# A change to a kernel

A Trainium2 kernel in raw Bass. Each change is traced through the code before it is run; then its result is given, and at the end why.

## The inputs

From the reference program:

~~~python
D_MODEL = 1024
BATCH = 1
SEQ = 512
DEPTH = 1
EPS = 1e-6
ROPE_THETA = 10000.0
NEG_INF = -1e30
SWA_HEADS = 8
SWA_KV_HEADS = 2
SWA_GROUP = SWA_HEADS // SWA_KV_HEADS
SWA_HEAD_DIM = 64
SWA_WINDOW = 128
SWA_BLOCK = 128
MLA_HEADS = 8
MLA_Q_RANK = 256
MLA_KV_RANK = 128
MLA_NOPE_DIM = 64
MLA_ROPE_DIM = 32
MLA_V_DIM = 64
MLA_QK_DIM = MLA_NOPE_DIM + MLA_ROPE_DIM
MLA_Q_BLOCK = 128
SWA_WIDTH = SWA_HEADS * SWA_HEAD_DIM
MLA_WIDTH = MLA_HEADS * MLA_V_DIM
MIX_WIDTH = SWA_WIDTH + MLA_WIDTH
IN_SIZES = (SWA_HEADS * SWA_HEAD_DIM,
            SWA_KV_HEADS * SWA_HEAD_DIM,
            SWA_KV_HEADS * SWA_HEAD_DIM,
            MLA_Q_RANK,
            MLA_KV_RANK,
            MLA_ROPE_DIM)
IN_WIDTH = int(sum(IN_SIZES))
IN_SPLITS = tuple(int(v) for v in np.cumsum(IN_SIZES)[:-1])
PEER_HEADS = 8
PEER_N_KEYS = 128
PEER_EXPERTS = PEER_N_KEYS * PEER_N_KEYS
PEER_QUERY_DIM = 256
PEER_HALF_DIM = PEER_QUERY_DIM // 2
PEER_TOPK = 16
PEER_TOKEN_BLOCK = 128
def setup_inputs(seed=0):
    out = dict(first_inputs(seed))
    for name, value in second_inputs(seed + 1).items():
        if name != "x":
            out[name + "_2"] = value
    return out
def setup_inputs(seed=0):
    import zlib
    import numpy as np
    out = dict(_drawn_inputs(seed))
    spreads = {}
    factors = {'b_ada': 2.761,
     'swa_sink': 8.0,
     'mla_q_norm': 8.0,
     'mla_kv_norm': 4.559,
     'out_norm_swa': 11.55,
     'out_norm_mla': 4.627,
     'final_norm': 2.718,
     'q_norm_g_2': 8.0,
     'k_norm_g_2': 8.0,
     'pool_b_2': 6.041,
     'pool_scale_2': 10.798,
     'norm2_g_2': 5.328}
    for name, (base, spread) in spreads.items():
        noise = np.random.default_rng([zlib.crc32(name.encode()), seed]).standard_normal(out[name].shape)
        drawn = base * np.exp(spread * noise) if base else spread * noise
        out[name] = __import__('jax').numpy.asarray(drawn.astype(out[name].dtype))
    for name, factor in factors.items():
        out[name] = (out[name] * factor).astype(out[name].dtype)
    return out
~~~

## The kernel

This version passes the check below. Parts that the changes do not touch are left out, as marked.

~~~python
from contextlib import ExitStack
import concourse.bass as bass
import numpy as np
from concourse import mybir
F32 = mybir.dt.float32
F32R = mybir.dt.float32r
U32 = mybir.dt.uint32
ALU = mybir.AluOpType
ACT = mybir.ActivationFunctionType
AX_X = mybir.AxisListType.X
P = 128
TOK = 512
TT = TOK // P
D = 1024
KD = D // P
EPS = 1e-6
# ... lines 17 to 19 left out
HD = 64
# ... lines 21 to 28 left out
NKEYS = 128
# ... lines 30 to 38 left out
def keep_awake(pe, bank, ones, n):
    for _ in range(n):
        pe.matmul(bank[:, 0:P], ones, ones, start=True, stop=True)
class Stream:
    def __init__(self, nc, tag, ring, items, last_block):
        self.R, self.Q = 4, 2
        self.last_block = last_block
        self.raw, self.hi, self.lo = ring
        self.landed = [nc.alloc_semaphore(f"{tag}_landed{i}") for i in range(self.R)]
        self.hi_ready = nc.alloc_semaphore(tag + "_hi_ready")
        self.lo_ready = nc.alloc_semaphore(tag + "_lo_ready")
        self.projected = nc.alloc_semaphore(tag + "_projected")
# ... lines 51 to 56 left out
        for n, (kind, _, _) in enumerate(items):
# ... lines 58 to 71 left out
    def loads(self, sp, first=0, last=None):
        for n in range(first, len(self.items) if last is None else last):
            kind, src, width = self.items[n]
            if n >= self.R:
                self.wait_free(sp, n - self.R)
            sp.dma_start(self.raw[:, n % self.R, 0:width], src).then_inc(self.landed[n % self.R], 16)
# ... lines 78 to 86 left out
    def split_lo(self, dve, s):
        if s >= len(self.where):
            return
        n = self.where[s]
        w = self.items[n][2]
        dve.wait_ge(self.hi_ready, s + 1)
        dve.tensor_tensor(self.lo[:, s % self.Q, 0:w], self.raw[:, n % self.R, 0:w],
                          self.hi[:, s % self.Q, 0:w].bitcast(F32), ALU.subtract).then_inc(self.lo_ready, 1)
    def weights(self, s, lo, hi):
        return self.hi[:, s % self.Q, lo:hi], self.lo[:, s % self.Q, lo:hi]
class Ahead:
    def __init__(self, nc, tag, ring, blocks):
        self.raw, self.hi, self.lo = ring
        self.blocks = blocks
        self.landed = [nc.alloc_semaphore(f"{tag}_landed{e}") for e in range(4)]
        self.hi_ready, self.lo_ready = nc.alloc_semaphore(tag + "_hi_ready"), nc.alloc_semaphore(tag + "_lo_ready")
        self.halves = 0
# ... lines 104 to 111 left out
    def split_lo(self, dve, e):
        self.halves += 1
        dve.wait_ge(self.hi_ready, self.halves)
        dve.tensor_tensor(self.lo[:, e, :], self.raw[:, e, :], self.hi[:, e, :].bitcast(F32), ALU.subtract).then_inc(self.lo_ready, 1)
class Third:
    def __init__(self, nc, tag, ring, s, n, landed, landings, projected, used, halves=(0, 1)):
        self.raw, self.hi, self.lo = ring
        self.halves = halves
        self.s, self.n, self.landed, self.landings, self.projected, self.used = s, n, landed, landings, projected, used
        self.half_used, self.half_hi, self.half_lo = [nc.alloc_semaphore(f"{tag}_third_{x}") for x in ("used", "hi", "lo")]
    def act(self, act, half, hi_ready):
        a = slice(self.halves[half] * TOK, self.halves[half] * TOK + TOK)
        if half == 0:
            act.wait_ge(self.landed, self.landings)
            act.wait_ge(self.half_used, 1)
        else:
            act.wait_ge(self.projected, self.used)
        act.activation(self.hi[:, self.s % 2, a], self.raw[:, self.n % 4, a], ACT.Copy).then_inc(hi_ready if half else self.half_hi, 1)
    def dve(self, dve, half, hi_ready, lo_ready):
        a = slice(self.halves[half] * TOK, self.halves[half] * TOK + TOK)
        if half == 0:
            dve.wait_ge(self.half_hi, 1)
        else:
            dve.wait_ge(hi_ready, self.s + 1)
        dve.tensor_tensor(self.lo[:, self.s % 2, a], self.raw[:, self.n % 4, a], self.hi[:, self.s % 2, a].bitcast(F32),
                          ALU.subtract).then_inc(lo_ready if half else self.half_lo, 1)
# ... lines 138 to 153 left out
        mm = three_pass(pe, out, w_hi, w_lo, x_hi[:, k, :], x_lo[:, k, :], k == 0, k == nk - 1)
# ... lines 155 to 167 left out
class Norms:
    def __init__(self, ctx, nc, tag, bank, sq=None, rstd=None):
        self.sq = sq if sq is not None else ctx.enter_context(nc.sbuf_tensor(tag + "_sq", [P, 2, TOK], F32))
        self.rstd = rstd if rstd is not None else ctx.enter_context(nc.sbuf_tensor(tag + "_rstd", [P, 2, TOK], F32))
        self.bank = bank
        self.sq_ready = nc.alloc_semaphore(tag + "_sq_ready")
        self.summed = nc.alloc_semaphore(tag + "_summed")
        self.inv_ready = nc.alloc_semaphore(tag + "_inv_ready")
        self.rstd_ready = nc.alloc_semaphore(tag + "_rstd_ready")
        self.mean_ready = nc.alloc_semaphore(tag + "_mean_ready")
    def squares(self, act, first, sources, ready=None):
        for n, src in enumerate(sources, first):
            if n >= 2:
                act.wait_ge(self.summed, n - 1)
            if ready is not None:
                act.wait_ge(ready, n - first + 1)
            act.activation(self.sq[:, n % 2, :], src, ACT.Square).then_inc(self.sq_ready, 1)
    def sums(self, pe, ones, group, first, count):
        if group:
            pe.wait_ge(self.mean_ready, group)
        for n in range(first, first + count):
            pe.wait_ge(self.sq_ready, n + 1)
            pe.matmul(self.bank, ones, self.sq[:, n % 2, :], start=(n == first),
                      stop=(n == first + count - 1)).then_inc(self.summed, 1)
# ... lines 192 to 199 left out
    def load_root(self, act, ones):
        act.activation(self.sq[:, 1, 0:1], ones[:, 0:1], ACT.Sqrt)
    def inverse(self, dve, group, upto, width):
        r = self.rstd[:, group % 2, :]
        if upto:
            dve.wait_ge(self.summed, upto)
        dve.tensor_scalar(r, self.bank, 1.0 / width, EPS, ALU.mult, ALU.add).then_inc(self.mean_ready, 1)
        dve.wait_ge(self.mean_ready, group + 1)
        dve.reciprocal(r, r).then_inc(self.inv_ready, 1)
    def root(self, act, group):
        r = self.rstd[:, group % 2, :]
        act.wait_ge(self.inv_ready, group + 1)
        act.activation(r, r, ACT.Sqrt).then_inc(self.rstd_ready, 1)
class TokenNorm:
    def __init__(self, ctx, nc, tag, columns, bank, sq, wide, eps=EPS):
        self.columns, self.bank, self.sq, self.wide, self.eps = columns, bank, sq, wide, eps
        self.r = ctx.enter_context(nc.sbuf_tensor(tag + "_r", [P, TT], F32))
        sem = lambda n: nc.alloc_semaphore(tag + "_" + n)
        self.squared, self.added, self.summed, self.step = sem("squared"), sem("acc"), sem("summed"), sem("step")
        self.rooted, self.spread_done = sem("rooted"), sem("spread")
    def square(self, act, n, src, ready, value, scale=1.0):
        if n >= 2:
            act.wait_ge(self.added, n - 1)
        if ready is not None:
            act.wait_ge(ready, value)
        act.activation(self.sq[:, n % 2, :], src, ACT.Square, scale=scale).then_inc(self.squared, 1)
    def load_root(self, act, ones):
        act.activation(self.r[:, 0:1], ones[:, 0:1], ACT.Sqrt)
# ... lines 228 to 239 left out
    def sums(self, pe, acc, ones_column):
        pe.wait_ge(self.added, KD)
        for t in range(TT):
            mm = pe.matmul(self.columns[:, t], acc[:, t * P:t * P + P], ones_column, start=True, stop=True)
        mm.then_inc(self.summed, 1)
    def inverse(self, dve):
        dve.wait_ge(self.summed, 1)
        dve.tensor_scalar(self.r[:].unsqueeze(2), self.columns, 1.0 / D, self.eps, ALU.mult, ALU.add).then_inc(self.step, 1)
        dve.wait_ge(self.step, 1)
        dve.reciprocal(self.r[:], self.r[:]).then_inc(self.step, 1)
    def root(self, act):
        act.wait_ge(self.step, 2)
        act.activation(self.wide.rearrange("p (t c) -> p t c", t=TT), self.r[:].unsqueeze(2).broadcast_to([P, TT, P]),
                       ACT.Sqrt).then_inc(self.rooted, 1)
    def spread(self, pe, ident):
        pe.wait_ge(self.rooted, 1)
        for t in range(TT):
            mm = pe.transpose(self.bank[:, t * P:t * P + P], self.wide[:, t * P:t * P + P], ident)
        mm.then_inc(self.spread_done, 1)
class HeadNorms:
    def __init__(self, ctx, nc, tag, columns, banks, sq, wide, ident):
        self.columns, self.banks, self.sq, self.wide, self.ident = columns, banks, sq, wide, ident
        self.r = ctx.enter_context(nc.sbuf_tensor(tag + "_r", [P, 2, 2 * TT], F32))
        sem = lambda n: nc.alloc_semaphore(tag + "_" + n)
        self.squared, self.summed, self.step, self.rooted, self.spread_done = (sem("squared"), sem("summed"), sem("step"), sem("rooted"),
                                                                              sem("spread"))
    def square(self, act, n, src):
        if n >= 2:
            act.wait_ge(self.summed, n - 1)
        act.activation(self.sq[:, n % 2, :], src, ACT.Square).then_inc(self.squared, 1)
    def sums(self, pe, n, pair_of_ones):
        pe.wait_ge(self.squared, n + 1)
        if n:
            pe.wait_ge(self.step, 2 * n - 1)
        for t in range(TT):
            mm = pe.matmul(self.columns[:, 2 * t:2 * t + 2], self.sq[:, n % 2, t * P:t * P + P], pair_of_ones, start=True, stop=True)
        mm.then_inc(self.summed, 1)
    def inverse(self, dve, n):
        r = self.r[:, n % 2, :]
        dve.wait_ge(self.summed, n + 1)
        if n >= 2:
            dve.wait_ge(self.rooted, n - 1)
        dve.tensor_scalar(r, self.columns, 1.0 / HD, EPS, ALU.mult, ALU.add).then_inc(self.step, 1)
        dve.wait_ge(self.step, 2 * n + 1)
        dve.reciprocal(r, r).then_inc(self.step, 1)
    def root(self, act, n):
        act.wait_ge(self.step, 2 * n + 2)
        if n >= 2:
            act.wait_ge(self.spread_done, n - 1)
        act.activation(self.wide[:, n % 2, :].rearrange("p (a c) -> p a c", c=HD),
                       self.r[:, n % 2, :].unsqueeze(2).broadcast_to([P, 2 * TT, HD]), ACT.Sqrt).then_inc(self.rooted, 1)
    def spread(self, pe, n, read):
        pe.wait_ge(self.rooted, n + 1)
        if n >= 2:
            pe.wait_ge(read, n - 1)
        for t in range(TT):
# ... lines 296 to 301 stand in the diff
        self.full = full if full is not None else ctx.enter_context(nc.sbuf_tensor(tag + "_full", [P, 2, TOK], F32))
        self.x_ready = nc.alloc_semaphore(tag + "_x_ready")
# ... lines 304 to 333 stand in the diff
            if shift is None:
                ins = act.activation(hi[:, n - first, :], self.full[:, n % 2, :], ACT.Copy)
# ... lines 336 to 359 stand in the diff
        self.x = ctx.enter_context(nc.sbuf_tensor(tag + "_x", [P, 2, TOK], F32))
        self.t = ctx.enter_context(nc.sbuf_tensor(tag + "_t", [P, 2, 2, TOK], F32))
        self.paired = nc.alloc_semaphore(tag + "_paired")
        self.terms = nc.alloc_semaphore(tag + "_terms")
        self.done = nc.alloc_semaphore(tag + "_done")
    def pe(self, pe, n, pairing, ready, value):
# ... lines 366 to 368 left out
        pe.matmul(self.banks[n % 2], pairing, self.x[:, n % 2, :], start=True, stop=True).then_inc(self.paired, 1)
# ... lines 370 to 373 left out
    def dve(self, dve, n, out, C, S, ready, value, rows=slice(0, P)):
# ... lines 375 to 379 left out
        dve.tensor_tensor(self.t[:, n % 2, 1, :], self.banks[n % 2], S, ALU.mult).then_inc(self.terms, 1)
        dve.wait_ge(self.terms, 2 * n + 2)
        dve.tensor_tensor(out, self.t[rows, n % 2, 0, :], self.t[rows, n % 2, 1, :], ALU.add).then_inc(self.done, 1)
    def dve_groups(self, dve, n, out, C, S, ready, value):
# ... lines 384 to 390 left out
        first, second = slice(0, HD), slice(HD, P)
# ... lines 392 to 395 left out
class Attention:
    LAG = 2
    def __init__(self, ctx, nc, tag, ps, units, ident, prob, probT, outs, sinks, mask_ident=None):
        self.units, self.ident, self.outs, self.sinks = units, ident, outs, sinks
        self.prob, self.probT, self.mask_ident = prob, probT, mask_ident
        self.S = [ps[:, b, :] for b in (0, 1, 7)]
        self.PT = [ps[:, 2, :], ps[:, 3, :]]
        self.O = [ps[:, 4, :], ps[:, 5, :]]
        sb = lambda n, s: ctx.enter_context(nc.sbuf_tensor(f"{tag}_{n}", s, F32))
        sem = lambda n: nc.alloc_semaphore(f"{tag}_{n}")
# ... lines 406 to 417 left out
    def pe(self, pe, beside=None):
        n = len(self.units)
        for i in range(n + self.LAG + 1):
            if i < n:
                q, k, _, _, _, mask = self.units[i]
# ... lines 423 to 450 left out
    def keep(self, eng, u):
# ... lines 452 to 455 left out
        dst, src = self.probT[u % len(self.probT)][:, 0:w], self.PT[u % 2][:, 0:w]
# ... lines 457 to 504 left out
    def act(self, act, beside=None):
        n = len(self.units)
        sunk = 0
        for i in range(n + self.LAG):
            if i < n:
                _, k, _, _, scale, _ = self.units[i]
# ... lines 511 to 514 left out
                act.activation(self.prob[i % len(self.prob)][:, 0:w], self.S[i % len(self.S)][:, 0:w], ACT.Exp, bias=self.bias[:, i:i + 1],
                               scale=scale, accum_out=self.sum[:, i:i + 1]).then_inc(self.exp_done, 1)
# ... lines 517 to 526 left out
class Turn:
    def __init__(self, ctx, nc, tag, banks, ident):
        self.banks, self.ident = banks, ident
        self.turned = nc.alloc_semaphore(tag + "_turned")
        self.hi_done = nc.alloc_semaphore(tag + "_hi_done")
        self.lo_done = nc.alloc_semaphore(tag + "_lo_done")
# ... lines 533 to 538 left out
    def act(self, act, n, hi, gain):
        act.wait_ge(self.turned, n + 1)
        act.activation(hi, self.banks[n % 2], ACT.Copy, scale=gain).then_inc(self.hi_done, 1)
    def dve(self, dve, n, lo, hi, gain):
        dve.wait_ge(self.hi_done, n + 1)
        dve.scalar_tensor_tensor(out=lo, in0=self.banks[n % 2], scalar=gain, in1=hi.bitcast(F32), op0=ALU.mult,
                                 op1=ALU.subtract).then_inc(self.lo_done, 1)
# ... lines 546 to 562 left out
def mixer1(nc, ps, ring, ahead, wide, xT, cols, mod, ident, ones, col, modc, xT_d, cols_d, sink_d, tabs_d, w_ada_d, w_in_d, w_q_up_d,
           w_kv_up_d, w_out_d):
    ADA_A = 2 * KD
    QLAT, KVLAT, KROPE, K, Q0, V, UPQ, UPK, UPV, OUT = 0, 2, 3, 4, 5, 9, 10, 18, 22, 26
    ADA_RAW = [0, 2, 4, 9, 11, 14, 15]
    ADA_FOLD = [1, 3, 5, 7, 6, 8, 10, 12, 13]
# ... lines 569 to 574 left out
    items += [("pooled", w_ada_d[m], SLOT) for m in range(ADA_A, ADA_A + ADA_OUT)]
    items += [("split", w_out_d[0], SLOT)]
    for m in range(1, KD):
        items += [("split", w_out_d[m], SLOT), ("pooled", w_ada_d[ADA_A + ADA_OUT + m - 1], SLOT)]
    items += [("pooled", w_ada_d[47], SLOT)]
    ROOT_AT, SCALE_AT, SPLIT_AT = 46, [50, 52, 54, 56], [58, 61]
# ... lines 581 to 583 left out
    with nc.cleanup_on_exit(), ExitStack() as ctx:
        sb = lambda n, s, d=F32: ctx.enter_context(nc.sbuf_tensor("a_" + n, s, d))
        sem = lambda n: nc.alloc_semaphore("a_" + n)
        stream = Stream(nc, "a_w", ring, items, last_block)
        projected = stream.projected
# ... lines 589 to 594 stand in the diff
        tables = ["pair_swa", "pair_mla", "mask", "C_swa", "S_swa", "C_mla", "S_mla"]
        tab = {n: sb(n, [P, TABS[n][1]]) for n in tables}
        sink, sink_neg = sb("sink", [P, NH]), sb("sink_neg", [P, NH])
# ... lines 598 to 602 left out
        ada_in = [sem(f"ada_in{m}") for m in range(ADA_A)]
# ... lines 604 to 608 left out
        lat = o_tok[:, 0, 0:3, :]
# ... lines 610 to 624 left out
        square = rotation.t[:, 1, 1, :]
        out_norms = TokenNorm(ctx, nc, "a_out", ps[:, 7, 0:TT].rearrange("p (t o) -> p t o", o=1), ps[:, 7, :], norms.sq, rotation.t[:, 0, :, :].rearrange("p a n -> p (a n)")[:, 0:TOK])
        acc = rotation.t[:, 1, 0, :]
        ones_in = sem("ones_in")
# ... lines 629 to 644 left out
        buffers = ([normed.x[:, 0, :], normed.x[:, 1, :], rotation.x[:, 0, :]],
                   [normed.full[:, 0, :], normed.full[:, 1, :], rotation.x[:, 1, :]])
        outs = [o_tok[:, m, t, :].rearrange("p (h d) -> p h d", h=NH) for m in range(2) for t in range(TT)]
        attention = Attention(ctx, nc, "a_att", ps, swa + mla, ident[:], *buffers, outs, [(sink[:], sink_neg[:])] * TT + [None] * TT, ident_r)
        NLOADS = 2 + len(tables)
        with nc.Block() as block:
            @block.sync
            def _(sp):
                def ada_load(m):
                    sp.dma_start(ada_w[m], w_ada_d[m].rearrange("p (a n) -> p a n", a=2)).then_inc(ada_in[m], 16)
                sp.dma_start(cols[:], cols_d).then_inc(cols_in, 16)
                for m in range(2):
                    ada_load(m)
                o, w = TABS["ones"]
                sp.dma_start(ones[:], tabs_d[:, o:o + w]).then_inc(ones_in, 16)
# ... lines 660 to 671 stand in the diff
                    sp.dma_start(dst[:], tabs_d[:, o:o + w]).then_inc(loaded, 16)
                stream.loads(sp, 4)
                stream.loads_ahead(sp, ahead)
# ... lines 675 to 682 stand in the diff
                    stream.wait_landed(pool, n)
                    if a:
                        pool.wait_ge(ada_partial, a)
                    pool.tensor_tensor(product[:], stream.raw[:, n % stream.R, :].rearrange("p (k c) -> p k c", k=KD),
                                       cact[:].unsqueeze(2).broadcast_to([P, KD, P]), ALU.mult).then_inc(stream.pooled_used, 1)
                    pool.wait_ge(stream.pooled_used, a + 1)
                    pool.tensor_tensor(product[:, 0:4], product[:, 0:4], product[:, 4:8], ALU.add).then_inc(ada_halved, 1)
                    pool.wait_ge(ada_halved, a + 1)
                    pool.tensor_tensor(product[:, 0:2], product[:, 0:2], product[:, 2:4], ALU.add).then_inc(ada_quartered, 1)
# ... lines 692 to 694 left out
                    pool.tensor_tensor(partial[:, a % 2, :], product[:, 0, :], product[:, 1, :], ALU.add).then_inc(ada_partial, 1)
            @block.tensor
            def _(pe):
                def ada(m):
# ... lines 699 to 708 left out
                def column(a):
                    pe.wait_ge(fold_ready, a + 1)
                    m = ADA_FOLD[a]
                    pe.matmul(ps[:, 6, m:m + 1], folded[a], ones[:, 0:1], start=True, stop=True).then_inc(fold_done, 1)
# ... lines 713 to 722 left out
                ada(0)
                ada(2)
                pe.wait_ge(ones_in, 16)
# ... lines 726 to 745 stand in the diff
                           third.half_used)
                pe.wait_ge(loaded, 16 * NLOADS)
                for j in range(2, 10):
                    if j == 2:
                        third.pe(pe, bank(j), in_hi, in_lo, stream.lo_ready).then_inc(projected, 1)
# ... lines 751 to 762 stand in the diff
                    out = bank(j)
                    s = 10 + h // 4
                    pe.wait_ge(stream.lo_ready, s + 1)
                    for k in range(2):
                        a = (h % 4) * 2 * P + k * P
                        w_hi, w_lo = stream.weights(s, a, a + P)
                        mm = three_pass(pe, out, w_hi, w_lo, latn_hi[:, k, :], latn_lo[:, k, :], k == 0, k == 1)
# ... lines 770 to 772 left out
                    if h == 1:
                        for t in range(TT):
                            mm = pe.transpose(ps[:, 4, t * P:t * P + P], vT[:, t * P:t * P + P], ident[:])
                        mm.then_inc(v_turned, 1)
                pe.wait_ge(stream.lo_ready, 13)
                for i in range(4):
                    j = UPK + i
                    w_hi, w_lo = stream.weights(12, i * P, i * P + P)
                    three_pass(pe, bank(j), w_hi, w_lo, latn_hi[:, 2, :], latn_lo[:, 2, :], True, True).then_inc(projected, 1)
# ... lines 782 to 826 left out
                keep_awake(pe, ps[:, 4, :], ones[:], 5)
                out_norms.spread(pe, ident[:])
                keep_awake(pe, ps[:, 4, :], ones[:], 5)
            @block.scalar
            def _(act):
                act.wait_ge(cols_in, 16)
                act.activation(cact[:], cols[:, COLS["c"]:COLS["c"] + KD], ACT.Silu).then_inc(silu_done, 1)
                def scale(b):
                    m = ADA_SCALED[b]
                    act.wait_ge(ada_in[m], 16)
                    if b >= 2:
                        act.wait_ge(multiplied, b - 1)
                    for k in range(KD):
                        ins = act.activation(scaled_w[b % 2][:, k, :], by_k(ada_w[m])[:, k, :], ACT.Copy, scale=cact[:, k:k + 1])
                    ins.then_inc(prod_ready, 1)
                act.wait_ge(silu_done, 1)
# ... lines 843 to 855 stand in the diff
                third.act(act, 1, stream.hi_ready)
                for j in range(OUT):
                    act.wait_ge(projected, j + 1)
                    src = ps[:, j % 2, :]
                    if j < KROPE:
                        ins = act.activation(lat[:, j, :], src, ACT.Copy)
                    elif j < V or UPQ <= j < UPK:
                        n = j - KROPE if j < V else j - UPQ + 6
                        rotation.x_free(act, n)
                        ins = act.activation(rotation.x[:, n % 2, :], src, ACT.Copy)
                    elif j == V:
                        ins = act.activation(vT, src, ACT.Copy)
                    elif j < UPV:
                        i = j - UPK
                        act.activation(kh[0:HD, 2 * i, :], src[0:HD, :], ACT.Copy)
                        ins = act.activation(kh[0:HD, 2 * i + 1, :], src[HD:P, :], ACT.Copy)
                    else:
                        ins = act.activation(v_mla[:, j - UPV, :], src, ACT.Copy)
                    ins.then_inc(kept, 1)
# ... lines 875 to 879 left out
                    if j == UPK:
                        act.wait_ge(loaded, 16 * NLOADS)
                        act.activation(mask_r, tab["mask"][:], ACT.Copy)
# ... lines 883 to 895 stand in the diff
                        act.wait_ge(rotation.done, 1)
                        act.activation(kh[HD:MLA_QK, a:a + 2, :], k_rope[HD:MLA_QK, :].rearrange("p (a n) -> p a n", a=1)
                                       .broadcast_to([ROPE_D, 2, TOK]), ACT.Copy).then_inc(shared, 1)
                def row_square(t):
# ... lines 900 to 902 left out
                    act.activation(square, o_tok[:, t // TT, t % TT, :], ACT.Square, accum_out=ss[:, t:t + 1]).then_inc(ss_ready, 1)
                def row_root(m):
                    act.wait_ge(ss_step, 2 * m + 2)
                    a = ss[:, m * TT:(m + 1) * TT]
                    act.activation(a, a, ACT.Sqrt).then_inc(root_done, 1)
# ... lines 908 to 937 left out
            def _(dve):
                dve.wait_ge(silu_done, 1)
                for a, m in enumerate(ADA_FOLD):
# ... lines 941 to 944 left out
                    else:
# ... lines 946 to 949 left out
                        dve.tensor_tensor(block, by_k(ada_w[m]), cact[:].unsqueeze(2).broadcast_to([P, KD, P]), ALU.mult).then_inc(fold_step, 1)
                        dve.wait_ge(fold_step, 2 * a + 1 + sum(x not in ADA_SCALED for x in ADA_FOLD[:a]))
                    done = 2 * a + sum(x not in ADA_SCALED for x in ADA_FOLD[:a + 1])
                    dve.tensor_tensor(block[:, 0:4], block[:, 0:4], block[:, 4:8], ALU.add).then_inc(fold_step, 1)
                    dve.wait_ge(fold_step, done + 1)
                    dve.tensor_tensor(block[:, 0:2], block[:, 0:2], block[:, 2:4], ALU.add).then_inc(fold_step, 1)
                    dve.wait_ge(fold_step, done + 2)
                    dve.tensor_tensor(folded[a], block[:, 0, :], block[:, 1, :], ALU.add).then_inc(fold_ready, 1)
                    if m in ADA_SCALED:
                        dve.wait_ge(fold_ready, a + 1)
# ... lines 960 to 965 stand in the diff
                dve.wait_ge(mod_step, 1)
                dve.tensor_scalar(mod[:, KD:2 * KD], mod[:, KD:2 * KD], 1.0, None, ALU.add).then_inc(mod_step, 1)
                dve.wait_ge(mod_step, 2)
                dve.wait_ge(norms.rstd_ready, 1)
                dve.sem_inc(normed.x_ready, KD)
                normed.dve_scaled(dve, lambda k: xT[:, k, :], norms.rstd[:, 0, :], lambda k: modc(1, k), lambda k: modc(0, k), in_hi, in_lo)
# ... lines 972 to 976 left out
                dve.tensor_tensor(wide[:, KD:2 * KD], fn, g1, ALU.mult)
                dve.tensor_tensor(wide[:, 0:KD], fn, fn, ALU.mult).then_inc(wide_step, 1)
                dve.wait_ge(wide_step, 1)
                dve.tensor_scalar(wide[:, 0:KD], wide[:, 0:KD], EPS, None, ALU.add).then_inc(wide_step, 1)
                for j in range(OUT):
                    if j and j in released and released[j] + stream.Q < OUT_SLOT:
                        stream.split_lo(dve, released[j] + stream.Q)
                    if KROPE < j < UPQ:
                        n = j - 1 - KROPE
# ... lines 986 to 988 left out
                            rotation.dve_groups(dve, n, k_pads, tab[C][:], tab[S][:], kept, j)
                        else:
                            rotation.dve(dve, n, out, tab[C][:], tab[S][:], kept, j)
# ... lines 992 to 1008 stand in the diff
                    a = ss[:, m * TT:(m + 1) * TT]
                    dve.wait_ge(ss_ready, TT * (m + 1))
                    dve.tensor_scalar(a, a, 1.0 / TOK, EPS, ALU.mult, ALU.add).then_inc(ss_step, 1)
                    dve.wait_ge(ss_step, 2 * m + 1)
                    dve.reciprocal(a, a).then_inc(ss_step, 1)
# ... lines 1014 to 1017 left out
                def rows_behind(i):
                    if i == ROOT_AT - 1:
                        row_inverse(0)
                    if i in SCALE_AT:
                        row_scale(0, SCALE_AT.index(i))
                    if i - 1 in SPLIT_AT:
# ... lines 1024 to 1054 left out
def program(nc, xT_d, cols_d, sink_d, tabs_d, w_ada_d, w_in_d, w_q_up_d, w_kv_up_d, w_out_d, w_query_d, keys_d,
# ... lines 1056 to 1060 left out
    with ExitStack() as ctx:
        ps = ctx.enter_context(nc.psum_tensor("ps", [P, 8, TOK], F32))
# ... lines 1063 to 1065 left out
        ident = ctx.enter_context(nc.sbuf_tensor("ident", [P, P], F32))
        ones = ctx.enter_context(nc.sbuf_tensor("ones", [P, P], F32))
        wide = ctx.enter_context(nc.sbuf_tensor("wide", [P, 2 * KD], F32))
        ring = [ctx.enter_context(nc.sbuf_tensor("w_" + n, [P, r, SLOT], d)) for n, r, d in (("raw", 4, F32), ("hi", 2, F32R), ("lo", 2, F32R))]
# ... lines 1070 to 1072 left out
        def col(name, k=0):
            return cols[:, COLS[name] + k:COLS[name] + k + 1]
# ... lines 1075 to 1081 left out
def peer(nc, ps, ring, ahead, wide, xT, ident, ones, col, modc, w_query_d, keys_d, U_d, V_d, G_d, G_turned_d, A_d, S_d):
# ... lines 1083 to 1097 left out
    AHEAD = 8
# ... lines 1099 to 1103 left out
    with nc.cleanup_on_exit(), ExitStack() as ctx:
        sb = lambda n, s, d=F32: ctx.enter_context(nc.sbuf_tensor("p_" + n, s, d))
        sem = lambda n: nc.alloc_semaphore("p_" + n)
        h_hi, h_lo = sb("h_hi", [P, KD, TOK], F32R), sb("h_lo", [P, KD, TOK], F32R)
        raw, hi, lo = ring
        hot = sb("hot", [P, 4, 2, TOK])
        normed = Normed(ctx, nc, "p_normed", hot[:, 2], hot[:, 3])
# ... lines 1111 to 1124 left out
        rest = sb("rest", [P, TT, NKEYS])
        full = sb("full", [P, 2, TOK])
# ... lines 1127 to 1150 left out
        keys_in, scored, picked, step = sem("keys_in"), sem("scored"), sem("picked"), sem("step")
# ... lines 1152 to 1164 left out
        out_norms = TokenNorm(ctx, nc, "p_out", ps[:, 7, 0:TT].rearrange("p (t o) -> p t o", o=1), ps[:, 7, :], hot[:, 0], hot[:, 1, 0, :],
                              EPS * EPS)
# ... lines 1167 to 1175 left out
        with nc.Block() as block:
# ... lines 1177 to 1500 left out
            def _(dve):
# ... lines 1502 to 1533 left out
                for t in range(TT):
                    halves = top[:, t, :, :].rearrange("p (h s) a -> p h s a", s=2)
                    base, a0 = 0, 0
                    for na, nb in NARROW:
                        shape = [P, NH, na, nb]
                        last = dve.tensor_tensor(cand[:, :, base:base + na * nb].rearrange("p h (a b) -> p h a b", a=na),
# ... lines 1540 to 1646 left out
                def slot(s):
# ... lines 1648 to 1654 left out
                    if s == 0:
                        ins = dve.tensor_scalar(y_tok[:], rows[:, 0, :], slot_w[:, 0:1], None, ALU.mult)
                    else:
                        dve.wait_ge(slot_done, s)
                        ins = dve.scalar_tensor_tensor(out=y_tok[:], in0=rows[:, s % AHEAD, :], scalar=slot_w[:, s:s + 1], in1=y_tok[:],
# ... lines 1660 to 1686 left out
def mixer2(nc, ps, ring, ahead, wide, xT, ident, ones, col, tabs_d, w_in2_d, pool_w_d, w_out2_d):
    POOL, OUT = 10, 14
# ... lines 1689 to 1694 left out
    PAD = max(POOL_WINDOWS) // 2
    LONG = TOK + 2 * PAD
    with nc.cleanup_on_exit(), ExitStack() as ctx:
        sb = lambda n, s, d=F32: ctx.enter_context(nc.sbuf_tensor("b_" + n, s, d))
        sem = lambda n: nc.alloc_semaphore("b_" + n)
        stream = Stream(nc, "b_w", ring, items, last_block)
        projected = stream.projected
        norms = Norms(ctx, nc, "b_norms", ps[:, 7, :])
        normed = Normed(ctx, nc, "b_normed")
# ... lines 1704 to 1726 left out
        attention = Attention(ctx, nc, "b_att", ps, units, ident[:], *buffers, outs, [None] * TT)
        NLOADS = len(tables)
        mix = raw_qk
        vT = normed.x[:, 0, :]
# ... lines 1731 to 1735 left out
        head_norms = HeadNorms(ctx, nc, "b_head", ps[:, 5, 0:2 * TT], [ps[:, 6, :], ps[:, 7, :]], norms.sq, norms.rstd, ident[:])
        out_norms = TokenNorm(ctx, nc, "b_out", ps[:, 7, 0:TT].rearrange("p (t o) -> p t o", o=1), ps[:, 7, :], norms.sq, norms.rstd[:, 0, :])
        out_acc = norms.rstd[:, 1, :]
        final = TokenNorm(ctx, nc, "b_final", ps[:, 6, 0:TT].rearrange("p (t o) -> p t o", o=1), ps[:, 6, :], rotation.x, rotation.t[:, 1, 0, :])
        acc = rotation.t[:, 1, 1, :]
# ... lines 1741 to 1747 stand in the diff
                for n in range(4):
                    sp.sem_inc(stream.landed[n], 16)
                for name, dst in tab.items():
                    o, w = TABS[name]
                    sp.dma_start(dst[:], tabs_d[:, o:o + w]).then_inc(loaded, 16)
                stream.loads(sp, 4)
# ... lines 1754 to 1756 left out
            def _(pe):
                keep_awake(pe, ps[:, 6, :], ones[:], 8)
                first_pair(pe, stream.weights, stream.lo_ready, [ps[:, 0, :], ps[:, 1, :]], in_hi, in_lo, normed.lo_done, projected,
# ... lines 1760 to 1833 left out
            def _(pool):
                pool.memset(u[:], 0.0).then_inc(padded, 1)
                steps = 0
                for g, w in enumerate(POOL_WINDOWS):
                    pool.wait_ge(kept, U_AT[g] + 1)
                    src, length, shift = u[:, g, :], LONG, 1
                    for s in range(g + 1):
# ... lines 1841 to 1845 left out
                        src, shift = win[:, s % 2, :], 2 * shift
                    first = PAD - w // 2
# ... lines 1848 to 1853 left out
            def _(act):
# ... lines 1855 to 1859 left out
                for j in range(10):
                    act.wait_ge(projected, j + 1)
                    src = ps[:, j % 2, :]
# ... lines 1863 to 1916 left out
            def _(dve):
# ... lines 1918 to 1941 left out
                def sums_and_pool(i):
                    if i in ADD_AT:
                        final.accumulate(dve, acc[:], ADD_AT.index(i))
                    if i in REST_AT:
                        g = REST_AT.index(i)
                        dve.wait_ge(pool_hi_done, g + 1)
                        dve.tensor_tensor(pool_lo[:, g, :], pooled[:, g, :], pool_hi[:, g, :].bitcast(F32), ALU.subtract).then_inc(pool_lo_done, 1)
                    if i in MIX_FULL_AT:
# ... lines 1950 to 1953 left out
                        dve.tensor_scalar(mix[:, g % 2, :], ps[:, 6, :], col("pool_b", g), col("pool_scale", g), ALU.add,
                                          ALU.mult).then_inc(mix_full, 1)
                    if i in MIX_REST_AT:
                        g = MIX_REST_AT.index(i)
# ... lines 1958 to 1965 stand in the diff
                        dve.scalar_tensor_tensor(out=xT[:, k, :], in0=xT[:, k, :], scalar=col("final_norm", k), in1=ps[:, 6, :],
                                                 op0=ALU.mult, op1=ALU.mult).then_inc(x_final, 1)
                attention.dve(dve, sums_and_pool)
                for n in range(4):
                    dve.wait_ge(turn.hi_done, n + 1)
                    dve.tensor_tensor(in_lo[:, n, :], turn.banks[n % 2], in_hi[:, n, :].bitcast(F32), ALU.subtract).then_inc(turn.lo_done, 1)
# ... lines 1972 to 1974 left out
                for m in range(KD):
                    if m:
                        stream.split_lo(dve, 13 + m)
                    if m == KD - 1:
                        ahead.split_lo(dve, 1)
                    dve.wait_ge(projected, OUT + m + 1)
                    dve.tensor_tensor(xT[:, m, :], bank(m), xT[:, m, :], ALU.add).then_inc(added, 1)
# ... lines 1982 to 1986 left out
def swiglu(nc, ps, ring, xT, ones, col, w_gu_d, w_down_d, out_d):
# ... lines 1988 to 1991 left out
    with nc.cleanup_on_exit(), ExitStack() as ctx:
        sb = lambda n, s, d=F32: ctx.enter_context(nc.sbuf_tensor("f_" + n, s, d))
        sem = lambda n: nc.alloc_semaphore("f_" + n)
        raw, hi, lo = ring
        normed = Normed(ctx, nc, "f_normed")
        in_hi, in_lo = sb("in_hi", [P, KD, TOK], F32R), sb("in_lo", [P, KD, TOK], F32R)
        act_hi, act_lo = sb("act_hi", [P, FB, TOK], F32R), sb("act_lo", [P, FB, TOK], F32R)
        silu, full = sb("silu", [P, 2, TOK]), normed.full
# ... lines 2000 to 2002 left out
        summed, added, stored = sem("summed"), sem("added"), sem("stored")
# ... lines 2004 to 2007 left out
        with nc.Block() as block:
            @block.sync
            def _(sp):
# ... lines 2011 to 2026 left out
            def _(pe):
# ... lines 2028 to 2058 left out
            def _(act):
# ... lines 2060 to 2146 left out
    C, S = rotation_tables(HD, pos, None)
    put("C_swa", np.tile(C, (2, 1)))
    put("S_swa", np.tile(S, (2, 1)))
    C, S = rotation_tables(ROPE_D, pos, None)
# ... lines 2151 to 2162 left out
def blocks_of(w):
    K, M = w.shape
# ... lines 2165 to 2220 left out
~~~

## The check

Each version is built for the chip and then run in the instruction-level simulator with its race detector on. The run must end, and the outputs must be finite and agree with the reference within bounds. A version can fail by a data race, a semaphore race, a deadlock, NaN or inf, wrong values, a read of memory that it has not written, or a refusal by the build. The simulator fills memory that was never written with NaN and refuses most reads of bytes that still belong to an earlier tile.

## Change 1, to the kernel above

~~~diff
--- before.py
+++ after.py
@@ -296,6 +296,41 @@
             c = slice(t * P, t * P + P)
             mm = pe.transpose(self.banks[n % 2][:, c], self.wide[:, n % 2, c], self.ident)
         mm.then_inc(self.spread_done, 1)
+class LatentNorms:
+    def __init__(self, ctx, nc, tag, columns, banks, sq, wide, ident):
+        self.columns, self.banks, self.sq, self.wide, self.ident = columns, banks, sq, wide, ident
+        self.r = ctx.enter_context(nc.sbuf_tensor(tag + "_r", [P, 2, TT], F32))
+        sem = lambda n: nc.alloc_semaphore(tag + "_" + n)
+        self.squared, self.summed, self.step, self.rooted, self.spread_done = (sem("squared"), sem("summed"), sem("step"), sem("rooted"),
+                                                                              sem("spread"))
+    def square(self, act, n, src):
+        if n == 2:
+            act.wait_ge(self.summed, 1)
+        act.activation(self.sq[:, n % 2, :], src, ACT.Square).then_inc(self.squared, 1)
+    def sums(self, pe, n, ones_column):
+        squares = [0, 1] if n == 0 else [2]
+        pe.wait_ge(self.squared, squares[-1] + 1)
+        for t in range(TT):
+            for i in squares:
+                mm = pe.matmul(self.columns[:, n * TT + t:n * TT + t + 1], self.sq[:, i % 2, t * P:t * P + P], ones_column,
+                               start=i == squares[0], stop=i == squares[-1])
+        mm.then_inc(self.summed, 1)
+    def inverse(self, dve, n):
+        r = self.r[:, n, :]
+        dve.wait_ge(self.summed, n + 1)
+        dve.tensor_scalar(r, self.columns[:, n * TT:n * TT + TT], 1.0 / ((2 - n) * P), EPS, ALU.mult, ALU.add).then_inc(self.step, 1)
+        dve.wait_ge(self.step, 2 * n + 1)
+        dve.reciprocal(r, r).then_inc(self.step, 1)
+    def root(self, act, n):
+        act.wait_ge(self.step, 2 * n + 2)
+        act.activation(self.wide[:, n, :].rearrange("p (t c) -> p t c", c=P),
+                       self.r[:, n, :].unsqueeze(2).broadcast_to([P, TT, P]), ACT.Sqrt).then_inc(self.rooted, 1)
+    def spread(self, pe, n):
+        pe.wait_ge(self.rooted, n + 1)
+        for t in range(TT):
+            c = slice(t * P, t * P + P)
+            mm = pe.transpose(self.banks[n][:, c], self.wide[:, n, c], self.ident)
+        mm.then_inc(self.spread_done, 1)
 class Normed:
     def __init__(self, ctx, nc, tag, x=None, full=None):
         self.x = x if x is not None else ctx.enter_context(nc.sbuf_tensor(tag + "_x", [P, 2, TOK], F32))
@@ -304,30 +339,6 @@
         self.full_ready = nc.alloc_semaphore(tag + "_full_ready")
         self.hi_done = nc.alloc_semaphore(tag + "_hi_done")
         self.lo_done = nc.alloc_semaphore(tag + "_lo_done")
-    def dve(self, dve, first, x, rstd, gain, shift, hi, lo, blocks):
-        def rest(n):
-            dve.wait_ge(self.full_ready, n + 1)
-            dve.wait_ge(self.hi_done, n + 1)
-            dve.tensor_tensor(lo[:, n - first, :], self.full[:, n % 2, :], hi[:, n - first, :].bitcast(F32),
-                              ALU.subtract).then_inc(self.lo_done, 1)
-        for n in range(first, first + blocks):
-            k = n - first
-            if n >= 2:
-                dve.wait_ge(self.lo_done, n - 1)
-            if rstd is None:
-                src = x(k)
-            else:
-                src = self.x[:, n % 2, :]
-                dve.tensor_tensor(src, x(k), rstd, ALU.mult).then_inc(self.x_ready, 1)
-            dve.wait_ge(self.x_ready, n + 1)
-            if shift is None:
-                ins = dve.tensor_scalar(self.full[:, n % 2, :], src, gain(k), None, ALU.mult)
-            else:
-                ins = dve.tensor_scalar(self.full[:, n % 2, :], src, gain(k), shift(k), ALU.mult, ALU.add)
-            ins.then_inc(self.full_ready, 1)
-            if k:
-                rest(n - 1)
-        rest(first + blocks - 1)
     def act(self, act, first, hi, blocks, shift=None):
         for n in range(first, first + blocks):
             act.wait_ge(self.full_ready, n + 1)
@@ -336,24 +347,26 @@
             else:
                 ins = act.activation(hi[:, n - first, :], self.full[:, n % 2, :], ACT.Identity, bias=shift(n - first))
             ins.then_inc(self.hi_done, 1)
-    def dve_scaled(self, dve, x, rstd, gain, shift, hi, lo):
+    def dve_scaled(self, dve, x, rstd, gain, shift, hi, lo, first=0, blocks=KD):
         def rest(k):
-            dve.wait_ge(self.hi_done, k + 1)
-            full = self.full[:, k % 2, :]
+            n = first + k
+            dve.wait_ge(self.hi_done, n + 1)
+            full = self.full[:, n % 2, :]
             if shift is None:
                 ins = dve.tensor_tensor(lo[:, k, :], full, hi[:, k, :].bitcast(F32), ALU.subtract)
             else:
                 ins = dve.scalar_tensor_tensor(out=lo[:, k, :], in0=full, scalar=shift(k), in1=hi[:, k, :].bitcast(F32),
                                                op0=ALU.add, op1=ALU.subtract)
             ins.then_inc(self.lo_done, 1)
-        for k in range(KD):
-            if k >= 2:
-                dve.wait_ge(self.lo_done, k - 1)
-            dve.scalar_tensor_tensor(out=self.full[:, k % 2, :], in0=x(k), scalar=gain(k), in1=rstd, op0=ALU.mult,
+        for k in range(blocks):
+            n = first + k
+            if n >= 2:
+                dve.wait_ge(self.lo_done, n - 1)
+            dve.scalar_tensor_tensor(out=self.full[:, n % 2, :], in0=x(k), scalar=gain(k), in1=rstd, op0=ALU.mult,
                                      op1=ALU.mult).then_inc(self.full_ready, 1)
             if k:
                 rest(k - 1)
-        rest(KD - 1)
+        rest(blocks - 1)
 class Rotation:
     def __init__(self, ctx, nc, tag, banks):
         self.banks = banks
@@ -589,6 +602,7 @@
         norms = Norms(ctx, nc, "a_norms", ps[:, 7, :])
         normed = Normed(ctx, nc, "a_normed")
         rotation = Rotation(ctx, nc, "a_rot", [ps[:, 2, :], ps[:, 3, :]])
+        latent_norms = LatentNorms(ctx, nc, "a_lat", ps[:, 5, 0:2 * TT], [ps[:, 7, :], ps[:, 4, :]], norms.sq, norms.rstd, ident[:])
         turn = Turn(ctx, nc, "a_turn", [ps[:, 2, :], ps[:, 3, :]], ident[:])
         in_hi, in_lo = sb("in_hi", [P, KD, TOK], F32R), sb("in_lo", [P, KD, TOK], F32R)
         latn_hi, latn_lo = sb("latn_hi", [P, 3, TOK], F32R), sb("latn_lo", [P, 3, TOK], F32R)
@@ -660,12 +674,9 @@
                 for m in range(2, 4):
                     ada_load(m)
                 sp.dma_start(xT[:], xT_d).then_inc(x_loaded, 16)
-                for m in range(4, 10):
+                for m in range(4, ADA_A):
                     ada_load(m)
-                stream.loads(sp, 0, 2)
-                for m in range(10, ADA_A):
-                    ada_load(m)
-                stream.loads(sp, 2, 4)
+                stream.loads(sp, 0, 4)
                 sp.dma_start(sink[:], sink_d).then_inc(loaded, 16)
                 for name, dst in [("ident", ident)] + list(tab.items()):
                     o, w = TABS[name]
@@ -675,8 +686,6 @@
                 ahead.settle(sp)
             @block.gpsimd
             def _(pool):
-                for s in range(2):
-                    stream.split_lo(pool, s)
                 pool.wait_ge(mod_step, 1)
                 for a, m in enumerate(ADA_POOL):
                     n = stream.pooled[a]
@@ -726,20 +735,23 @@
                 column(0)
                 column(1)
                 keep_awake(pe, ps[:, 4, :], ones[:], 8)
-                ada(4)
                 for k in range(KD):
                     pe.wait_ge(norms.sq_ready, k + 1)
                     pe.matmul(norms.bank, ones[:], x_square(k), start=k == 0, stop=k == KD - 1).then_inc(norms.summed, 1)
                 column(2)
+                ada(4)
                 column(3)
+                keep_awake(pe, ps[:, 4, :], ones[:], 3)
                 ada(9)
                 column(4)
+                keep_awake(pe, ps[:, 4, :], ones[:], 3)
+                ada(11)
                 column(5)
-                ada(11)
+                keep_awake(pe, ps[:, 4, :], ones[:], 3)
                 ada(14)
-                column(6)
+                keep_awake(pe, ps[:, 4, :], ones[:], 3)
                 ada(15)
-                for a in range(7, len(ADA_FOLD)):
+                for a in range(6, len(ADA_FOLD)):
                     column(a)
                 keep_awake(pe, ps[:, 4, :], ones[:], 12)
                 first_pair(pe, stream.weights, stream.lo_ready, [ps[:, 0, :], ps[:, 1, :]], in_hi, in_lo, normed.lo_done, projected,
@@ -751,12 +763,14 @@
                     else:
                         dense_block(pe, stream, j, bank(j), in_hi, in_lo).then_inc(projected, 1)
                     if j == KROPE:
-                        norms.sums(pe, ones[:], 1, KD, 2)
+                        latent_norms.sums(pe, 0, ones[:, 0:1])
+                    if j == K:
+                        latent_norms.sums(pe, 1, ones[:, 0:1])
+                    if j in (K, Q0):
+                        latent_norms.spread(pe, j - K)
                     if KROPE < j:
                         n = j - 1 - KROPE
                         rotation.pe(pe, n, tab["pair_mla" if n == 0 else "pair_swa"][:], kept, j)
-                    if j == K:
-                        norms.sums(pe, ones[:], 2, KD + 2, 1)
                 pe.wait_ge(normed.lo_done, KD + 3)
                 for h in range(NH):
                     j = UPQ + h
@@ -843,13 +857,13 @@
                 act.wait_ge(x_loaded, 16)
                 for k in range(KD):
                     act.activation(x_square(k), xT[:, k, :], ACT.Square).then_inc(norms.sq_ready, 1)
-                scale(0)
-                scale(1)
+                for b in range(4):
+                    scale(b)
+                act.wait_ge(ones_in, 16)
+                out_norms.load_root(act, ones)
                 stream.split_hi(act, 0)
+                scale(4)
                 stream.split_hi(act, 1)
-                scale(2)
-                scale(3)
-                scale(4)
                 norms.root(act, 0)
                 normed.act(act, 0, in_hi, KD, lambda k: modc(0, k))
                 third.act(act, 0, stream.hi_ready)
@@ -883,13 +897,15 @@
                         act.activation(ident_r, ident[:], ACT.Copy).then_inc(rounded, 1)
                     if j == KVLAT:
                         act.wait_ge(kept, KVLAT + 1)
-                        norms.squares(act, KD, [lat[:, i, :] for i in range(3)])
+                        for i in range(2):
+                            latent_norms.square(act, i, lat[:, i, :])
+                    if j == KROPE:
+                        latent_norms.square(act, 2, lat[:, 2, :])
+                        latent_norms.root(act, 0)
                     if j == K:
-                        norms.root(act, 1)
+                        latent_norms.root(act, 1)
+                        normed.act(act, KD, latn_hi, 2)
                     if j == Q0:
-                        norms.root(act, 2)
-                        normed.act(act, KD, latn_hi, 2)
-                    if j == Q0 + 1:
                         normed.act(act, KD + 2, latn_hi[:, 2:3, :], 1)
                     if Q0 < j <= Q0 + 4:
                         a = 2 * (j - Q0 - 1)
@@ -960,6 +976,8 @@
                         dve.sem_inc(multiplied, 1)
                     if a == SUMS_BY - 1:
                         norms.inverse(dve, 0, KD, D)
+                    if a >= len(ADA_FOLD) - 2:
+                        stream.split_lo(dve, a - (len(ADA_FOLD) - 2))
                 dve.wait_ge(raw_done, len(ADA_RAW))
                 dve.wait_ge(fold_done, len(ADA_FOLD))
                 dve.tensor_tensor(mod[:, 0:ADA_A], ps[:, 6, 0:ADA_A], cols[:, 0:ADA_A], ALU.add).then_inc(mod_step, 1)
@@ -992,17 +1010,17 @@
                     if UPQ < j <= UPK:
                         n = 5 + j - UPQ
                         rotation.dve(dve, n, qh[0:MLA_QK, n - 6, :], tab["C_mla"][:], tab["S_mla"][:], kept, j, slice(0, MLA_QK))
+                    if j == KROPE:
+                        latent_norms.inverse(dve, 0)
                     if j == K:
-                        norms.inverse(dve, 1, KD + 2, 2 * P)
+                        latent_norms.inverse(dve, 1)
+                        dve.wait_ge(latent_norms.spread_done, 1)
+                        normed.dve_scaled(dve, lambda k: lat[:, k, :], ps[:, 7, :], lambda k: col("mla_q_norm", k), None,
+                                          latn_hi, latn_lo, KD, 2)
                     if j == Q0:
-                        norms.inverse(dve, 2, KD + 3, P)
-                        dve.wait_ge(norms.rstd_ready, 2)
-                        normed.dve(dve, KD, lambda k: lat[:, k, :], norms.rstd[:, 1, :], lambda k: col("mla_q_norm", k), None,
-                                   latn_hi, latn_lo, 2)
-                    if j == Q0 + 1:
-                        dve.wait_ge(norms.rstd_ready, 3)
-                        normed.dve(dve, KD + 2, lambda k: lat[:, 2, :], norms.rstd[:, 0, :], lambda k: col("mla_kv_norm"), None,
-                                   latn_hi[:, 2:3, :], latn_lo[:, 2:3, :], 1)
+                        dve.wait_ge(latent_norms.spread_done, 2)
+                        normed.dve_scaled(dve, lambda k: lat[:, 2, :], ps[:, 4, :], lambda k: col("mla_kv_norm"), None,
+                                          latn_hi[:, 2:3, :], latn_lo[:, 2:3, :], KD + 2, 1)
                 dve.wait_ge(shared, 4)
                 dve.wait_ge(negated, 1)
                 def row_inverse(m):
@@ -1741,7 +1759,8 @@
         x_final = sem("x_final")
         HIGH_AT, REST_AT, MIX_AT, MIX_FULL_AT, MIX_HIGH_AT, MIX_REST_AT = [0, 1, 2, 3], [1, 2, 3, 4], [4, 6, 8, 10], [5, 7, 9, 11], [6, 8, 10, 12], [8, 10, 12, 13]
         SQUARE_AT, ADD_AT = [5, 7, 14, 15, 16, 17, 18, 19], [6, 14, 15, 16, 17, 18, 19, 20]
-        SPLIT_AT, SUMS_AT, INVERSE_AT, ROOT_AT, SPREAD_AT, SCALE_AT = 13, 21, 22, 23, 24, 25
+        SPLIT_LO_AT = 23
+        SPLIT_AT, SUMS_AT, INVERSE_AT, ROOT_AT, SPREAD_AT, SCALE_AT = 13, 21, 22, 23, 25, 26
         with nc.Block() as block:
             @block.sync
             def _(sp):
@@ -1958,8 +1977,9 @@
                         dve.wait_ge(mix_hi, g + 1)
                         dve.tensor_tensor(in_lo[:, 4 + g, :], mix[:, g % 2, :], in_hi[:, 4 + g, :].bitcast(F32), ALU.subtract).then_inc(mix_lo, 1)
                     if i == INVERSE_AT:
+                        final.inverse(dve)
+                    if i == SPLIT_LO_AT:
                         stream.split_lo(dve, 12)
-                        final.inverse(dve)
                     k = i - SCALE_AT
                     if 0 <= k < KD:
                         dve.wait_ge(final.spread_done, 1)
~~~

### Trace

1. The hunks in order.
 - `LatentNorms` is new: columns `ps[:, 5, 0:8]`, banks 7 and 4, scratch `norms.sq` and `norms.rstd`, own `r` [P, 2, 4], five semaphores.
 - `Normed.dve` is removed. `dve_scaled` gains `first` and `blocks`.
 - In mixer1 sync, all ada loads precede `stream.loads(sp, 0, 4)`.
 - GpSimd loses `split_lo` 0 and 1; the Vector fold loop gains them.
 - PE reorders `ada`, `column` and `keep_awake` on banks 4 and 6.
 - PE's projection loop runs `latent_norms.sums` and `spread` at KROPE=3, K=4, Q0=5.
 - ScalarE reorders `scale` and `split_hi`, and calls `out_norms.load_root`.
 - ScalarE and VectorE use the new norm at j=2..5.
 - mixer2 moves `split_lo(dve, 12)` from i=22 to 23, SPREAD_AT to 25 and SCALE_AT to 26.

2. Semaphore counts in `dve_scaled`. The first call leaves `full_ready`, `hi_done` and `lo_done` at 8. The second has first=8, blocks=2. For n=8 it waits `lo_done >= 7` and writes full slot 0. For n=9 it waits for 8 and writes slot 1; then `rest(0)` waits `hi_done >= 9` and `rest(1)` waits for 10. ScalarE's `normed.act(act, KD, latn_hi, 2)` waits `full_ready` 9 and 10. The third call, first=10, waits `lo_done >= 9`, then `hi_done >= 11`. PE's `pe.wait_ge(normed.lo_done, KD + 3)` is 11. All agree.

3. Is the split of weights 0 and 1 live? `len(ADA_FOLD)` is 9, so VectorE runs `split_lo` after a=7 and a=8, waiting `hi_ready` 1 and 2. ScalarE reaches `split_hi(act, 0)` after scale(3), which needs `multiplied >= 2`, then scale(4) needs `multiplied >= 3`. These come from the early scaled folds. The load of slot 0 waits on no consumer. No cycle shows; the exact ADA_SCALED list is left out. `lo_ready` now has its first two increments from VectorE, so one engine orders them.

4. The new ScalarE `out_norms.load_root` reads `ones[:, 0:1]` after `act.wait_ge(ones_in, 16)`, so the bytes are landed. It writes `r[:, 0:1]`, overwritten much later by `out_norms.inverse`, behind `summed`. The Trainium skill's PSUM page calls ScalarE and VectorE queues strict FIFO, so later ScalarE increments cover that write. Closed.

5. Do the projection trips deadlock?
 - ScalarE j=2: waits `kept >= 3`, squares lat 0 and 1 into sq slots 0 and 1; `squared`=2.
 - PE j=3: block 3, then `sums(0)` waits 2, writes bank 5 columns 0..3; `summed`=1.
 - ScalarE j=3: `square(2)` waits `summed >= 1`, overwrites sq slot 0, `squared`=3; then `root(0)` waits `step >= 2`.
 - VectorE j=3: `inverse(0)` waits `summed >= 1`, gives step 1 and 2.
 - PE j=4: block 4, `sums(1)` waits `squared >= 3`, then `spread(0)` waits `rooted >= 1`, then rotation 0 on `kept` 4.
 - VectorE j=4: rotation 0, `inverse(1)` to step 4, then `spread_done >= 1` and the scaled pair.
 - ScalarE j=4: `root(1)` waits step 4, then normed.act.
 - PE j=5: `spread(1)` waits `rooted >= 2`.
 Each wait is met by something earlier. No cycle on the printed lines.

6. Bank 7: `spread(0)` overwrites norms.bank after `rooted` 1, which ScalarE gives after `step` 2, and that follows VectorE's `norms.inverse(dve, 0, KD, D)` in VectorE's queue. The scaled pair reads it before `lo_done` 10, and attention's bank 7 use comes after 11. Bank 4: `spread(1)` is read before `lo_done` 11; PE's v transposes at h=1 come after that wait. rstd slot 0 is rewritten by `root(0)` after `step` 2, behind VectorE's first `dve_scaled`. These close. Each `scalar_tensor_tensor` has one PSUM input, which is legal.

7. Bank 5 is left. `inverse(0)` runs `dve.tensor_scalar(r, self.columns[:, n * TT:n * TT + TT], ...)`, a VectorE read of bank 5, columns 0..3. `sums(1)` writes columns 4..7 of the same bank, on all 128 partitions. Is the PE write ordered after the read? Its sole wait is `pe.wait_ge(self.squared, squares[-1] + 1)`, value 3. The third increment comes from ScalarE's `square(2)`, which waits only `summed >= 1`, the very value that releases `inverse(0)`. ScalarE's `root(0)`, which does wait for the step, is issued after `square(2)`. So `squared` = 3 carries nothing about `step` = 1.

8. Could another PE wait carry it? `spread(0)` waits for `rooted`, but stands after `sums(1)` in the j=4 trip. Block 4 uses a weight slot whose `split_lo`, by the printed rule `released[j] + stream.Q`, VectorE issues at the head of an earlier or same trip; slot 4 follows block 2, so VectorE j=2, ahead of `inverse(0)`. Block 4's output bank needs an early `kept`, issued by ScalarE before `root(0)`. The body of `dense_block` is left out, but those are its visible dependences. `HeadNorms.sums` has `pe.wait_ge(self.step, 2 * n - 1)` and `Norms.sums` has a `mean_ready` wait; the new class has neither.

9. Does disjoint-column placement close it? The skill's PSUM page says any PE write and VectorE read in one bank and quadrant collide even at different columns, and that guarding goes by bank and quadrant. Data values survive: `start` clears bits and leaves columns 0..3 intact. In practice block 4's matmuls put several microseconds between the two, so an actual overlap is unlikely; a checker working by ordering would still report it, one working by bytes or by time would not.

10. mixer2: `split_lo(dve, 12)` waits `hi_ready`, with ScalarE's side in left-out lines. Scaling now covers i=26..33. With 32 units and LAG 2, ScalarE's loop ends at 33; VectorE's loop bound is left out. SPREAD_AT=25 precedes the reader at 26.

11. Counts, liveness and operands close. The one open ordering is PE's `sums(1)` write into bank 5 against VectorE's `inverse(0)` read, missing on every schedule though rarely overlapping in time. The forecast is a PSUM bank race, with real doubt because the columns are disjoint.

Verdict before the run: it fails with a data race (chance of passing: 45 in 100).

### Result

The version failed with a data race.

~~~text
PsumBankConflict: PSUM bank conflict (core 0): PE WRITE(ps) and the earlier DVE READ(ps) both use PSUM bank 5, partitions 0-31, and nothing orders them: the earlier instruction is DVE instruction #63 and engine PE is only synchronized with DVE instructions through #61.
Prior Instruction I-3104 : DVE TensorScalarPtr wait:S[a_lat_summed]>=1 out=[dt.float32@a_lat_r_set:[[8, 128], [1, 4]]] in=[dt.float32@ps_set+2560:[[4096, 128], [1, 4]], 0.00390625, 0.000001] op0=AluOpType.mult reverse0=False op1=AluOpType.add reverse1=False apply_transpose=False is_tensor_scalar_addr=False is_scalar_tensor_tensor=False is_tensor_tensor_scan=False negate_second_output=False  update:S[a_lat_step]++1
Current Instruction I-795 :  PE Matmult wait:S[a_lat_squared]>=3 out=[dt.float32@ps_set+2564:[[4096, 128], [1, 1]]] in=[dt.float32@ones_set:[[128, 128], [1, 1]], dt.float32@a_norms_sq_set:[[1024, 128], [1, 128]]] start_tensor_calc=True stop_tensor_calc=True tile_size=(128, 128) tile_position=(0, 0) 
~~~

## Trying a fix

Step 7 found this fault. Offset 2560 is bank 5, column 0, which DVE #63 reads in `inverse(0)`; 2564 is column 4, which PE writes first in `sums(1)`. The `squared` wait for 3 does not cover `a_lat_step` 1, and PE knows DVE only through #61.

~~~diff
--- before.py
+++ after.py
@@ -311,4 +311,6 @@
         squares = [0, 1] if n == 0 else [2]
         pe.wait_ge(self.squared, squares[-1] + 1)
+        if n:
+            pe.wait_ge(self.step, 2 * n - 1)
         for t in range(TT):
             for i in squares:
~~~

The wait for `step` 1 puts the completed bank 5 read before every write of `sums(1)`. VectorE gives that step at j=3 after `summed` 1, which PE raised at j=3, so no cycle appears. The later `step` increments come from the same VectorE queue. Banks 7 and 4 are ordered by `rooted`, `spread_done` and `lo_done`. The remaining risk is a hidden fault in mixer2's shifted schedule or in a left-out line. Chance of passing: 88 in 100.

The patched version passed the check.

The passing run confirms that this one wait closes the bank 5 fault and that nothing hidden showed behind it in mixer1 or mixer2; the patched version was not run on a chip. The patch cures the fault. It gives up only the overlap of `sums(1)` with the read in `inverse(0)`, and every part of the change stays. `HeadNorms.sums` already holds the same kind of wait.

## Why change 1 failed

The deciding rule is the Trainium skill's PSUM page: guard by bank × quadrant, since disjoint columns still collide. Before the change `Norms.sums` did so through `pe.wait_ge(self.mean_ready, group)`, whose increment sits on the reading `tensor_scalar`.

By that page an overlap on a chip raises `PSUM_COLLISION`, and a colliding read mostly gets wrong data. Block 4's matmuls make overlap unlikely (not run), but nothing forbids it.

The trace in hindsight. The forecast was right, with the real cause. Step 7 decided it, and step 9 added that disjoint columns in one bank do not help. Step 9's "Data values survive" holds only for what the bank stores: the value that VectorE reads can be wrong if the two accesses overlap. The counts in steps 2 and 5 recompute.

Step 8 rested on the left-out body of `dense_block` and on unseen `released` entries; the message settles that these carried no order for the read. Step 10's 32 units and step 3's reading of ADA_SCALED rested on left-out lines; the patched version, which differs only by the added wait, shows no fault there in the check. Step 9's doubt about how a checker works is settled: this one reports by bank and by ordering. Its "several microseconds" stays not run.

To carry over. When a change packs two accumulation groups into the same PSUM bank and quadrant, check that the later group's matmuls and the other engine's read of the earlier group are ordered, directly or through a chain of waits, even at disjoint columns. A wait on a producer released by the same semaphore value as that read does not by itself order them.
